# A change to a kernel

A Trainium2 kernel in Tile for eight cores. Each change is traced through the code before it is run; then its result is given, and at the end why.

## The inputs

From the reference program:

~~~python
D_MODEL = 1024
BATCH = 1
SEQ = 512
DEPTH = 1
CHUNK = 64
N_META = 16
D_CONV = D_MODEL // 4
CONV_WIDTH = 31
N_Q_HEADS = 8
N_KV_HEADS = 2
HEAD_DIM = 64
D_ATTN = N_Q_HEADS * HEAD_DIM
D_KV = N_KV_HEADS * HEAD_DIM
WINDOW = 128
N_PREV_CHUNKS = WINDOW // CHUNK - 1
N_HGRN_HEADS = 4
HGRN_DIM = 64
D_HGRN = N_HGRN_HEADS * HGRN_DIM
D_MIX = D_CONV + D_ATTN + D_HGRN
IN_SPLITS = (2 * D_CONV, D_ATTN, D_KV, D_KV, D_HGRN, D_HGRN, D_HGRN, D_HGRN)
D_IN_PROJ = 2 * D_CONV + D_ATTN + 2 * D_KV + 4 * D_HGRN
N_GROUPS = 4
EXPERTS_PER_GROUP = 8
N_EXPERTS = N_GROUPS * EXPERTS_PER_GROUP
TOP_K = 2
D_EXPERT = D_MODEL // 4
EPS = 1e-6
kernel_name = "hymba_chunked_conv_swa_hgrn2_hmoe"
_drawn_inputs = setup_float32
def setup_float32(seed: int = 0) -> dict:
    key = jax.random.key(0)
    ks = jax.random.split(key, 24)
    def n(k, shape, scale):
        return scale * jax.random.normal(k, shape, jnp.float32)
    return {
        "x": n(ks[0], (BATCH, SEQ, D_MODEL), 1.0),
        "meta_tokens": n(ks[1], (N_META, D_MODEL), 1.0),
        "mix_norm": 1.0 + n(ks[2], (DEPTH, D_MODEL), 0.02),
        "w_in": n(ks[3], (DEPTH, D_MODEL, D_IN_PROJ), D_MODEL ** -0.5),
        "conv_dw_w": n(ks[4], (DEPTH, CONV_WIDTH, D_CONV), CONV_WIDTH ** -0.5),
        "conv_dw_b": n(ks[5], (DEPTH, D_CONV), 0.02),
        "conv_ln_g": 1.0 + n(ks[6], (DEPTH, D_CONV), 0.02),
        "conv_ln_b": n(ks[7], (DEPTH, D_CONV), 0.02),
        "attn_sinks": n(ks[8], (DEPTH, N_Q_HEADS), 0.5),
        "hgrn_lb_logits": n(ks[9], (DEPTH, D_HGRN), 0.5),
        "hgrn_norm_g": 1.0 + n(ks[10], (DEPTH, D_HGRN), 0.02),
        "w_out": n(ks[11], (DEPTH, D_MIX, D_MODEL), D_MIX ** -0.5),
        "ffn_norm": 1.0 + n(ks[12], (DEPTH, D_MODEL), 0.02),
        "w_router_group": n(ks[13], (DEPTH, D_MODEL, N_GROUPS), D_MODEL ** -0.5),
        "b_router_group": n(ks[14], (DEPTH, N_GROUPS), 0.01),
        "w_router_expert": n(ks[15], (DEPTH, D_MODEL, N_EXPERTS), D_MODEL ** -0.5),
        "b_router_expert": n(ks[16], (DEPTH, N_EXPERTS), 0.01),
        "w_exp_gate": n(ks[17], (DEPTH, N_EXPERTS, D_MODEL, D_EXPERT), D_MODEL ** -0.5),
        "w_exp_up": n(ks[18], (DEPTH, N_EXPERTS, D_MODEL, D_EXPERT), D_MODEL ** -0.5),
        "w_exp_down": n(ks[19], (DEPTH, N_EXPERTS, D_EXPERT, D_MODEL), D_EXPERT ** -0.5),
        "final_norm": 1.0 + n(ks[20], (D_MODEL,), 0.02),
    }
def setup_float32(seed=0):
    import zlib
    import numpy as np
    out = dict(_drawn_inputs(seed))
    spreads = {}
    factors = {'conv_ln_g': 9.369,
     'conv_ln_b': 3.949,
     'attn_sinks': 15.319,
     'hgrn_norm_g': 11.845,
     'b_router_group': 11.442,
     'b_router_expert': 12.745,
     'final_norm': 8.67,
     'ffn_norm': 2.673}
    for name, (base, spread) in spreads.items():
        noise = np.random.default_rng([zlib.crc32(name.encode()), seed]).standard_normal(out[name].shape)
        drawn = base * np.exp(spread * noise) if base else spread * noise
        out[name] = __import__('jax').numpy.asarray(drawn.astype(out[name].dtype))
    for name, factor in factors.items():
        out[name] = (out[name] * factor).astype(out[name].dtype)
    return out
def setup_inputs():
    return {k: jnp.asarray(v).astype(jnp.bfloat16) for k, v in setup_float32(0).items()}
~~~

## The kernel

This version passes the check below. Parts that the changes do not touch are left out, as marked.

~~~python
import numpy as np
import ml_dtypes
import concourse.tile as tile
import concourse.bass as bass
from concourse import mybir
BF = mybir.dt.bfloat16
F32 = mybir.dt.float32
I32 = mybir.dt.int32
U8 = mybir.dt.uint8
ALU = mybir.AluOpType
AF = mybir.ActivationFunctionType
AX = mybir.AxisListType
G8 = [list(range(8))]
EPS = 1e-6
C = 96
# ... lines 16 to 18 left out
def _consts():
    bf = ml_dtypes.bfloat16
    r = np.arange(128)
    ident = np.eye(128)
# ... lines 23 to 31 left out
    dist = np.full((128, 4, 208), 1.0e9, np.float32)
    for j in range(4):
        for rr in range(128):
            qc = 2 * j + rr // 64
            qpos = 16 + 128 * j + rr
            kk = 128 * j - 64 + np.arange(192)
# ... lines 38 to 41 left out
    masks = np.zeros((128, 6, 128), np.uint8)
    for li, m in enumerate((0, 1, 2, 4, 8, 16)):
# ... lines 44 to 53 left out
def kernel(tc, ins, outs):
# ... lines 55 to 59 left out
    eye_d = nc.inline_tensor(np.eye(8, dtype=np.float32), name="eye_const")
    slope_d = nc.inline_tensor(np.array([[-8.0 * 2.0 ** -(i + 1)] for i in range(8)], np.float32), name="slope_const")
    V, S, P, T = nc.vector, nc.scalar, nc.gpsimd, nc.tensor
    def dbg(name, ap):
# ... lines 64 to 71 stand in the diff
            return pp.tile([128, n], dt, name=name, tag="b", bufs=4)
        def ph(name):
            return pp.tile([128, 2, 512], F32, name=name, tag="h", bufs=2)
        pid = nc.sync.partition_id()
        oth = pid + 1 - 2 * (pid % 2)
        half = pid // 2
        quad = pid // 4
        D_ = nc.sync.dma_start
        xt = st([128, 5, 1024], BF, "xt")
        x = ins["x"]
        for a in range(4):
            S.dma_start(out=xt[:, a, :], in_=x[0, a * 128:(a + 1) * 128, :])
        S.dma_start(out=xt[0:16, 4, :], in_=ins["meta_tokens"][:, :])
        NCB = 128 * 3 + 32 + C + 64
        cb = st([128, NCB], BF, "cb")
        D_(out=cb[:], in_=cb_d[:, :])
        ident, lt, pqb, i4 = cb[:, 0:128], cb[:, 128:256], cb[:, 256:384], cb[:, 384:416]
        iota1 = cb[:, 416:416 + C]
# ... lines 90 to 95 stand in the diff
            D_(out=wt[:, :, col0:col0 + n], in_=w_in[0, :, bass.ds(start, n)].rearrange("(k p) c -> p k c", p=128))
        ldw(0, 64, half * 64 + 1280)
        ldw(64, 64, half * 64 + 1536)
        ldw(128, 32, pid * 32 + 256)
        ldw(160, 32, pid * 32)
        ldw(192, 32, pid * 32 + 1792)
        ldw(224, 32, oth * 32 + 1792)
        ldw(256, 32, pid * 32 + 2048)
        ldw(288, 64, quad * 64 + 1152)
        ldw(352, 64, pid * 64 + 512)
# ... lines 106 to 109 left out
        D_(out=cwn[0:7], in_=cdw[0, 0:28, bass.ds(pid * 32, 32)].rearrange("(m j) c -> m j c", j=4))
        D_(out=cwn[7:8, 0:3, :], in_=cdw[0, 28:31, bass.ds(pid * 32, 32)].rearrange("(m j) c -> m j c", m=1))
        masks = st([128, 6, 128], U8, "masks")
        D_(out=masks[:], in_=mask_d[:, :].rearrange("p (l t) -> p l t", l=6))
        dist = st([128, 4, 208], F32, "dist")
        D_(out=dist[:], in_=dist_d[:, :].rearrange("p (j t) -> p j t", j=4))
        oh8 = st([128, 8], F32, "oh8")
        D_(out=oh8[:], in_=eye_d[bass.ds(pid, 1), :].to_broadcast([128, 8]))
        slope = st([128, 1], F32, "slope")
        D_(out=slope[:], in_=slope_d[bass.ds(pid, 1), :].to_broadcast([128, 1]))
        sink_b = st([128, 1], BF, "sink_b")
        D_(out=sink_b[:], in_=ins["attn_sinks"][0:1, bass.ds(pid, 1)].to_broadcast([128, 1]))
        ngb = st([128, 32], BF, "ngb")
        D_(out=ngb[:], in_=ins["hgrn_norm_g"][0:1, bass.ds(pid * 32, 32)].to_broadcast([128, 32]))
        cvb = st([64, 3, 256], BF, "cvb")
        D_(out=cvb[:, 0, :], in_=ins["conv_dw_b"][0:1, :].to_broadcast([64, 256]))
        D_(out=cvb[:, 1, :], in_=ins["conv_ln_g"][0:1, :].to_broadcast([64, 256]))
        D_(out=cvb[:, 2, :], in_=ins["conv_ln_b"][0:1, :].to_broadcast([64, 256]))
        wo = st([128, 8, 1024], BF, "wo")
        w_out = ins["w_out"]
        D_(out=wo[:, 0:2, :], in_=w_out[0, 0:256, :].rearrange("(k p) n -> p k n", p=128))
        for r in range(8):
# ... lines 132 to 140 stand in the diff
            D_(out=gffn[32 * q:32 * q + 32, :], in_=ins["ffn_norm"][0:1, cs].to_broadcast([32, 256]))
            D_(out=gfin[32 * q:32 * q + 32, :], in_=ins["final_norm"][cs].rearrange("(o d) -> o d", o=1).to_broadcast([32, 256]))
# ... lines 143 to 171 stand in the diff
        P.memset(pTp[:], 0.0)
        pTm = st([128, 512], BF, "pTm")
        P.memset(pTm[:], 0.0)
        Hs = st([128, 2, 544], BF, "Hs")
        P.memset(Hs[:], 0.0)
        identf = st([128, 128], F32, "identf")
        V.tensor_copy(identf[:], ident)
        pqf = st([128, 128], F32, "pqf")
        P.tensor_copy(pqf[:], pqb)
        xTb = st([128, 8, 528], BF, "xTb")
        gmp = pb("gmp", 8, BF)
        T.transpose(gmp[:, 0:8], gm8[:], ident[0:8, 0:8])
# ... lines 184 to 209 stand in the diff
        rsp = ph("rsp")
        for (b, c0, a, n) in ((0, 0, 4, 16), (0, 16, 0, 128), (0, 144, 1, 128), (1, 0, 2, 128), (1, 128, 3, 128)):
            T.matmul(rsp[:, b, c0:c0 + n], rst[:, a:a + 1].to_broadcast([128, 128]), identf[:, 0:n], start=True, stop=True)
        rsH = st([128, 272], F32, "rsH")
        S.activation(rsH[0:64, :], rsp[0:64, 0, 0:272], AF.Copy, scale=0.5)
# ... lines 215 to 236 stand in the diff
        projH(pq_, 0, 64, False, True)
        uf = st([128, 272], F32, "uf")
        V.tensor_mul(uf[:], pf[:, 0:272], rsH[:])
        tf = st([128, 272], F32, "tf")
        S.activation(tf[:], uf[:], AF.Tanh)
        f = st([128, 272], F32, "f")
        V.tensor_scalar(f[:], tf[:], 0.5, 0.5, ALU.mult, ALU.add)
        kk = st([128, 272], F32, "kk")
        V.tensor_scalar(kk[:], tf[:], -0.5, 0.5, ALU.mult, ALU.add)
# ... lines 246 to 253 left out
        while m < 256:
            nb = 256 // (2 * m)
            fv = Fs[m].rearrange("p (n h) -> p n h", h=2)
# ... lines 257 to 260 left out
        Km = st([128, 16], F32, "Km")
# ... lines 262 to 264 left out
        while m < 16:
            nb = 16 // (2 * m)
            kv = Km[:].rearrange("p (n h m) -> p n h m", h=2, m=m)
            fv = Fm.rearrange("p (n h) -> p n h", h=2)
# ... lines 269 to 275 left out
        P.tensor_copy(Fsh[64:128, :], Fs[256][0:64, :])
        P.tensor_scalar(Km[64:128, :], Km[64:128, :], Fsh[64:128, :], None, ALU.mult)
        def small_level(li, kt, qt):
            pl = ph("pl")
            for H in range(2):
                hs = slice(64 * H, 64 * H + 64)
                for b2 in range(2):
# ... lines 283 to 302 stand in the diff
                    hs = slice(64 * H, 64 * H + 64)
                    if m == 32:
                        for b2 in range(2):
                            for i in (0, 2):
                                c = b2 * 128 + i * 32
                                T.matmul(pl[32 * i:32 * i + 32, H, b2 * 32:b2 * 32 + 32], K[hs, c:c + 32], Q[hs, c + 32:c + 64], start=True, stop=True, tile_position=(64 * H, 32 * i))
                    elif m == 64:
                        for b2 in range(2):
# ... lines 311 to 341 stand in the diff
        V.tensor_copy(cw[:], cwp[:, 0:8])
        cwd = st([128, 8, 32], BF, "cwd")
        for m in range(8):
            V.tensor_scalar(cwd[:, m, :], i4, cw[:, m:m + 1], None, ALU.mult)
        pC = pb("pC")
# ... lines 347 to 351 left out
        for H in range(2):
            c0 = 0 if H == 0 else 16
            V.tensor_mul(uC[64 * H:64 * H + 64, c0:], pC[64 * H:64 * H + 64, c0:272], rsH[64 * H:64 * H + 64, c0:])
            rows = slice(64 * H + 32, 64 * H + 64)
            S.activation(tC[rows, c0:], uC[64 * H:64 * H + 32, c0:], AF.Tanh)
            V.scalar_tensor_tensor(hC[rows, c0:], tC[rows, c0:], 1.0, uC[rows, c0:], ALU.add, ALU.mult)
            S.copy(chl[rows, 0, c0:], hC[rows, c0:])
            V.tensor_sub(chl[rows, 1, c0:], hC[rows, c0:], chl[rows, 0, c0:])
            for j in range(4):
# ... lines 361 to 366 stand in the diff
            for h in range(2):
                for m in range(8):
                    lv = Hs[:, h, 4 * m + b:4 * m + b + 509:4]
                    T.matmul(pcv[:, b * 32:b * 32 + 32], lv, cwd[:, m, :], start=(i == 0), stop=(i == 15))
                    i += 1
        csend = st([128, 4, 32], F32, "csend")
        V.tensor_copy(csend[:].rearrange("p b c -> p (b c)"), pcv[:, 0:128])
        crecv = st([64, 8, 32], F32, "crecv")
# ... lines 375 to 439 stand in the diff
        for j in range(4):
            T.transpose(pT[:, j * 128:(j + 1) * 128], pr[:, j, 64:192], ident)
            if j > 0:
                T.transpose(pT2[64:128, j * 128:(j + 1) * 128], pr[:, j, 0:64], ident, tile_position=(0, 64))
            T.transpose(pT2[0:16, j * 128:(j + 1) * 128], pr[:, j, 192:208], ident, tile_position=(0, 0))
        S.copy(pTs[:], pT[:])
# ... lines 446 to 448 left out
        po = pb("po")
        for j in range(4):
            sl = slice(j * 128, (j + 1) * 128)
            T.matmul(po[0:64, sl], vb[:, j, :], pTs[:, sl], start=True, stop=False)
            if j > 0:
                T.matmul(po[0:64, sl], vb[:, j - 1, :], pTp[:, sl], start=False, stop=False)
            T.matmul(po[0:64, sl], vb[:, 4, :], pTm[:, sl], start=False, stop=True)
        S.copy(asend[:], po[0:64, :])
        dbg("asend", asend[:])
        Ya = st([128, 4, 64], BF, "Ya")
        with tc.collective(replica_groups=G8, shared_outs=[Ya[:]], sems=1) as cc:
            inc = cc.remote_dma_broadcast_einops(Ya[:], asend[:], remote_sem=cc.sems[0], rearrange="R (c p) (S t) -> S (R p) c t", sizes=dict(c=4, t=64))
            cc.wait_inc(cc.sems[0], inc, acquire=[Ya[:]])
# ... lines 462 to 474 stand in the diff
        S.activation(osq[:], oh[:, 0:256], AF.Square)
        hr = st([128, 4], F32, "hr")
        V.tensor_reduce(hr[:], osq[:].rearrange("p (b e) -> p b e", b=4), AX.X, ALU.add)
        V.tensor_scalar(hr[:], hr[:], 1.0 / 64, EPS, ALU.mult, ALU.add)
        P.tensor_tensor(hr[:], hr[:], negh[:, 0:4], ALU.pow)
        V.tensor_tensor(gg[:], gg[:], hr[:].unsqueeze(2).to_broadcast([128, 4, 32]), ALU.mult)
        yh = st([128, 4, 32], F32, "yh")
        V.tensor_tensor(yh[:], gg[:], oh[:, 0:256].rearrange("p (b e) -> p b e", b=4)[:, :, 0:32], ALU.mult)
        dbg("yh", yh[:].rearrange("p b e -> p (b e)"))
        yb = st([128, 4, 2, 32], BF, "yb")
        S.copy(yb[:, :, 0, :], yh[:])
        V.tensor_sub(yb[:, :, 1, :], yh[:], yb[:, :, 0, :])
        pyt = pb("pyt", 512, BF)
        for tb in range(4):
            T.transpose(pyt[0:64, tb * 128:(tb + 1) * 128], yb[:, tb].rearrange("p h e -> p (h e)"), ident)
        hsend = st([64, 512], BF, "hsend")
        V.tensor_copy(hsend[:], pyt[0:64, :])
        Yh = st([128, 4, 64], BF, "Yh")
# ... lines 493 to 498 stand in the diff
        z = st([64, 256], F32, "z")
        V.tensor_add(z[:], crecv[:].rearrange("p r c -> p (r c)"), cvf[:, 0, :])
        bst = st([64, 6], F32, "bst")
# ... lines 502 to 505 left out
        V.tensor_scalar(rv[:], mv[:, 1:2], EPS, None, ALU.add)
        P.tensor_tensor(rv[:], rv[:], negh[0:64, 0:1], ALU.pow)
        V.tensor_scalar(z[:], z[:], mv[:, 0:1], rv[:], ALU.subtract, ALU.mult)
# ... lines 509 to 517 left out
        for h_ in range(2):
# ... lines 519 to 536 left out
        jk = st([128, 256], F32, "jk")
        jk2 = st([128, 256], F32, "jk2")
        def rowscale(hj, name, n):
            s_ = st([128, n], F32, "s_" + name)
            for i, hp in enumerate(hj):
                if i == 0:
                    S.activation(jk[:], hp, AF.Square, accum_out=s_[:, i:i + 1])
                else:
                    V.scalar_tensor_tensor(jk2[:], hp, 1.0, hp, ALU.mult, ALU.mult, accum_out=s_[:, i:i + 1])
            pS = pb("ps_" + name, 64)
            T.matmul(pS[:, 0:n], pqf[:], s_[:], start=True, stop=True)
            r_ = st([128, n], F32, "r_" + name)
# ... lines 549 to 568 stand in the diff
                    T.transpose(xtp[:, (fb * 2 + j) * 128:(fb * 2 + j + 1) * 128], src[:, j, fb * 128:(fb + 1) * 128], ident)
            for fb in range(2):
                (S.copy if fb == 0 else V.tensor_copy)(xT[:, 2 * hl + fb].rearrange("p q j t -> p j q t"),
# ... lines 572 to 584 stand in the diff
        pen = st([64, 4], F32, "pen")
        V.tensor_scalar(pen[:], lg[:, 0:4], gmx[:], -1.0e30, ALU.is_lt, ALU.mult)
        ngm = st([64, 1], F32, "ngm")
        V.tensor_scalar(ngm[:], gmx[:], -1.0, None, ALU.mult)
        eg = st([64, 4], F32, "eg")
        gs = st([64, 1], F32, "gs")
        S.activation(eg[:], lg[:, 0:4], AF.Exp, bias=ngm[:], accum_out=gs[:])
        le = st([64, 32], F32, "le")
        V.tensor_tensor(le[:].rearrange("p (g e) -> p g e", g=4), lg[:, 4:36].rearrange("p (g e) -> p g e", g=4),
# ... lines 594 to 603 left out
        V.scalar_tensor_tensor(dn[:], e2[:], 1.0, gs[:], ALU.add, ALU.mult)
        V.reciprocal(dn[:], dn[:])
        ms2 = st([64, 32], F32, "ms2")
        V.tensor_scalar(ms2[:], le[:], top[:, 1:2], dn[:], ALU.is_ge, ALU.mult)
        cs_ = st([64, 32], BF, "cs_")
        V.tensor_mul(cs_[:], ee[:], ms2[:])
        dbg("comb", ee[:])
        cw8 = st([128, 4, 32], BF, "cw8")
# ... lines 612 to 617 stand in the diff
        V.tensor_reduce(w[:], wsel[:], AX.X, ALU.add)
        mk = st([128, 16], BF, "mk")
        V.tensor_scalar(mk[:], w[:], 0.0, None, ALU.is_gt)
        pc = pb("pc", 64)
        T.matmul(pc[:, 0:16], lt, mk[:], start=True, stop=False, skip_group_check=True)
        for s_ in range(1, 4):
            T.matmul(pc[:, 4 * s_:16], ones_b[:], mk[:, 0:16 - 4 * s_], start=False, stop=(s_ == 3), skip_group_check=True)
        pos = st([128, 16], F32, "pos")
        V.scalar_tensor_tensor(pos[:], pc[:, 0:16], 1.0, mk[:], ALU.add, ALU.mult)
# ... lines 627 to 629 left out
        NS = 4 * C
        sel = st([128, 4, NS], BF, "sel")
        XgT = st([128, 8, NS], BF, "XgT")
        cT = st([128, 3, 4, 128], BF, "cT")
        wsl = st([128, 3], F32, "wsl")
        Yg = st([128, 3, 1024], BF, "Yg")
        act = st([128, 4, 2, C], BF, "act")
        tg = st([128, 4, 2 * C], F32, "tg")
        sgl = st([128, 4, 2 * C], F32, "sgl")
        part = st([128, 4, 1024], BF, "part")
# ... lines 640 to 647 left out
        for gp in range(2):
            for k in range(8):
                pg = pb("pg")
                for a in range(4):
                    lv = X[:, (k // 2) * 2 + a % 2, (a // 2) * 256 + (k % 2) * 128:(a // 2) * 256 + (k % 2) * 128 + 128]
# ... lines 653 to 679 left out
        pws = pb("pws", 64)
# ... lines 681 to 684 left out
        for i in range(3):
            pt = pb("pct2", 512, BF)
            for a in range(4):
# ... lines 688 to 697 stand in the diff
                    for n in range(2):
                        pq2 = pb("pq2")
                        for i in range(3):
                            T.matmul(pq2[:], cT[:, i, a, :], Yg[:, i, n * 512:(n + 1) * 512], start=(i == 0), stop=(i == 2))
                        evac(part[:, a, n * 512:(n + 1) * 512], pq2[:])
                incs.append(cc.remote_dma_broadcast_einops(Z[j][:].rearrange("p a f -> p (a f)"), part[:, 2 * j:2 * j + 2, :].rearrange("p a f -> p (a f)"),
                                                           remote_sem=cc.sems[j], rearrange="R (S p) f -> S (R p) f"))
            incs2 = []
            for j in range(2):
                cc.wait_inc(cc.sems[j], incs[j], acquire=[Z[j][:]])
                pz = pb("pz", 256)
                for q_ in range(4):
                    for a2 in range(2):
                        T.matmul(pz[32 * q_:32 * q_ + 32, :], sa[:, a2, :], Z[j][:, a2, q_ * 256:(q_ + 1) * 256], start=(a2 == 0), stop=(a2 == 1), tile_position=(0, 32 * q_), skip_group_check=True)
# ... lines 712 to 720 stand in the diff
                        in_=fin[j][16 * r:16 * r + 16].rearrange("p (q a) f -> p q a f", a=2))
~~~

## The check

Each version is built for the chip and then run in the instruction-level simulator with its race detector on. The run must end, and the outputs must be finite and agree with the reference within bounds. A version can fail by a data race, a semaphore race, a deadlock, NaN or inf, wrong values, a read of memory that it has not written, or a refusal by the build. The simulator fills memory that was never written with NaN and refuses most reads of bytes that still belong to an earlier tile. Tile gives a tile its slot at its first write; tiles of one tag take their slots in the order in which the code first writes them, while other ready work may be reordered; a deadlock over slots is found when the kernel is built. The race detector takes semaphore waits and drains, with what follows from them, as order. Queue order serves between TensorE's matmuls and transposes, except in the row-tile case below; on another engine it does not order a compute instruction's write after an earlier compute instruction's read, whatever the distance. It also counts as data races, when nothing orders them, two engines on one PSUM bank and 32-partition quadrant, reads included; two matmuls from different row tiles of one tiling mode into one bank and quadrant; and two Pool instructions in which different Q7 cores both read or both write the same 16 partitions, the cores being counted from each operand's start partition. A wait on an engine's compute instruction covers its earlier compute instructions. Most reads of SBUF or PSUM bytes last written under another tensor's name are refused, padding included.

## Change 1, to the kernel above

~~~diff
--- before.py
+++ after.py
@@ -64,8 +64,8 @@
         if DBG is not None:
             DBG(nc, name, ap)
     with tc.sbuf_pool(name="sb", bufs=1) as sb, tc.psum_pool(name="ps", bufs=1) as pp:
-        shared = {"X": "s1", "xTb": "s1", "part": "s2", "whi": "s2", "XgT": "s3", "xt": "s3", "Yg": "s4", "wt": "s4", "Z0": "s5", "wlo": "s5",
-                  "tg": "s6", "dist": "s6", "sgl": "s7", "sm": "s7", "sqv": "s8", "E256": "s8", "sqj": "s9", "xn": "s9"}
+        shared = {"X": "s1", "fin_": "s1", "xTb": "s1", "part": "s2", "whi": "s2", "XgT": "s3", "xt": "s3", "Yg": "s4", "wt": "s4", "Z0": "s5", "wlo": "s5",
+                  "tg": "s6", "dist": "s6", "sgl": "s7", "sm": "s7", "jk": "s9", "sqj": "s9"}
         def st(shape, dt, name):
             return sb.tile(shape, dt, name=name, tag=shared.get(name, name))
         def pb(name, n=512, dt=F32):
@@ -90,6 +90,8 @@
         sa = cb[:, 416 + C:480 + C].rearrange("p (a t) -> p a t", a=2)
         gm8 = st([8, 128], BF, "gm8")
         D_(out=gm8[:], in_=ins["mix_norm"][0, :].rearrange("(k p) -> k p", p=128))
+        gf8 = st([8, 128], BF, "gf8")
+        D_(out=gf8[:], in_=ins["ffn_norm"][0, :].rearrange("(k p) -> k p", p=128))
         w_in = ins["w_in"]
         wt = st([128, 8, 480], BF, "wt")
         def ldw(col0, n, start):
@@ -132,9 +134,23 @@
             D_(out=wo[16 * r:16 * r + 16, 2:6, :], in_=w_out[0, 256 + 64 * r:320 + 64 * r, :].rearrange("(c p) n -> p c n", p=16))
         for r in range(8):
             D_(out=wo[16 * r:16 * r + 16, 6:8, :], in_=w_out[0, 768 + 32 * r:800 + 32 * r, :].rearrange("(c p) n -> p c n", p=16))
+        wgu = st([128, 4, 8, 512], BF, "wgu")
+        wdn = st([128, 4, 2, 1024], BF, "wdn")
+        def load_expert(g, after=None):
+            if after is not None:
+                P.tensor_copy(wgu[0:1, g, 0, 0:1], after)
+                P.tensor_copy(wgu[0:1, g, 0, 256:257], after)
+                P.tensor_copy(wdn[0:1, g, 0, 0:1], after)
+            D_(out=wgu[:, g, :, 0:256], in_=ins["w_exp_gate"][0, bass.ds(pid + 8 * g, 1), :, :].rearrange("e (k p) f -> p (e k) f", p=128))
+            D_(out=wgu[:, g, :, 256:512], in_=ins["w_exp_up"][0, bass.ds(pid + 8 * g, 1), :, :].rearrange("e (k p) f -> p (e k) f", p=128))
+            D_(out=wdn[:, g], in_=ins["w_exp_down"][0, bass.ds(pid + 8 * g, 1), :, :].rearrange("e (k p) f -> p (e k) f", p=128))
+        load_expert(0)
         x_own = st([128, 2, 256], BF, "x_own")
         gffn = st([128, 256], BF, "gffn")
         gfin = st([128, 256], BF, "gfin")
+        wr = st([128, 8, 36], BF, "wr")
+        D_(out=wr[:, :, 0:4], in_=ins["w_router_group"][0].rearrange("(k p) e -> p k e", p=128))
+        D_(out=wr[:, :, 4:36], in_=ins["w_router_expert"][0].rearrange("(k p) e -> p k e", p=128))
         for q in range(4):
             cs = slice(256 * q, 256 * q + 256)
             D_(out=x_own[32 * q:32 * q + 32, :, :], in_=x[0, bass.ds(pid * 64, 64), cs].rearrange("(j t) f -> t j f", j=2))
@@ -143,29 +159,33 @@
         rb_b = st([64, 36], BF, "rb_b")
         D_(out=rb_b[:, 0:4], in_=ins["b_router_group"][0:1, :].to_broadcast([64, 4]))
         D_(out=rb_b[:, 4:36], in_=ins["b_router_expert"][0:1, :].to_broadcast([64, 32]))
-        wr = st([128, 8, 36], BF, "wr")
-        D_(out=wr[:, :, 0:4], in_=ins["w_router_group"][0].rearrange("(k p) e -> p k e", p=128))
-        D_(out=wr[:, :, 4:36], in_=ins["w_router_expert"][0].rearrange("(k p) e -> p k e", p=128))
-        wgu = st([128, 4, 8, 512], BF, "wgu")
-        wdn = st([128, 4, 2, 1024], BF, "wdn")
-        for g in range(4):
-            D_(out=wgu[:, g, :, 0:256], in_=ins["w_exp_gate"][0, bass.ds(pid + 8 * g, 1), :, :].rearrange("e (k p) f -> p (e k) f", p=128))
-            D_(out=wgu[:, g, :, 256:512], in_=ins["w_exp_up"][0, bass.ds(pid + 8 * g, 1), :, :].rearrange("e (k p) f -> p (e k) f", p=128))
-            D_(out=wdn[:, g], in_=ins["w_exp_down"][0, bass.ds(pid + 8 * g, 1), :, :].rearrange("e (k p) f -> p (e k) f", p=128))
+        load_expert(1)
         ones_b = st([128, 128], BF, "ones_b")
         V.memset(ones_b[:], 1.0)
         negh = st([128, 5], F32, "negh")
         V.memset(negh[:], -0.5)
         ss = st([128, 5], F32, "ss")
         V.memset(ss[:], 1.0)
-        AT = st([128, 4, 128], F32, "AT")
-        P.memset(AT[:], 0.0)
+        warm = st([128, 512], BF, "warm")
+        V.memset(warm[:], 0.0)
+        wps = ph("wps")
+        for i in range(9):
+            T.matmul(wps[:, 0, :], ones_b[:], warm[:], start=True, stop=True)
+        ATh = st([128, 4, 128], BF, "ATh")
+        ATl = st([128, 4, 128], BF, "ATl")
+        P.memset(ATh[:], 0.0)
+        P.memset(ATl[:], 0.0)
         D = st([128, 4, 32], F32, "D")
         P.memset(D[:], 0.0)
-        EM = st([128, 512], F32, "EM")
-        P.memset(EM[:], 0.0)
+        EMh = st([128, 512], BF, "EMh")
+        EMl = st([128, 512], BF, "EMl")
+        P.memset(EMh[:], 0.0)
+        P.memset(EMl[:], 0.0)
         iv = st([128, 5, 64], F32, "iv")
-        P.memset(iv[:, 4, :], 0.0)
+        ivh = st([128, 5, 64], BF, "ivh")
+        ivl = st([128, 5, 64], BF, "ivl")
+        P.memset(ivh[:, 4, :], 0.0)
+        P.memset(ivl[:, 4, :], 0.0)
         vb = st([128, 5, 64], BF, "vb")
         P.memset(vb[:, 4, :], 0.0)
         pTp = st([128, 512], BF, "pTp")
@@ -184,26 +204,22 @@
         gmix = st([128, 8], F32, "gmix")
         V.tensor_copy(gmix[:], gmp[:, 0:8])
         sqj = st([128, 1024], BF, "sqj")
-        sqv = st([128, 1024], BF, "sqv")
-        for k in range(8):
-            xp = pb("xp", 528, BF)
-            T.transpose(xp[:, 0:16], xt[0:16, 4, k * 128:(k + 1) * 128], ident[0:16, 0:16])
-            for a in range(4):
-                T.transpose(xp[:, 16 + a * 128:144 + a * 128], xt[:, a, k * 128:(k + 1) * 128], ident)
-            (V.tensor_copy if k % 2 == 0 else S.copy)(xTb[:, k, :], xp[:])
-        for a in range(5):
+        for a in (0, 1, 2, 3, 4):
             M = 128 if a < 4 else 16
-            if a in (0, 2, 4):
-                S.activation(sqj[0:M], xt[0:M, a, :], AF.Square, accum_out=ss[0:M, a:a + 1])
-            else:
-                V.scalar_tensor_tensor(sqv[0:M], xt[0:M, a, :], 1.0, xt[0:M, a, :], ALU.mult, ALU.mult, accum_out=ss[0:M, a:a + 1])
+            c0 = 16 + 128 * a if a < 4 else 0
+            xp = pb("xp", 1024, BF)
+            for k in range(8):
+                T.transpose(xp[:, k * M:(k + 1) * M], xt[0:M, a, k * 128:(k + 1) * 128], ident[0:M, 0:M])
+            V.tensor_copy(xTb[:, :, c0:c0 + M], xp[:, 0:8 * M].rearrange("p (k t) -> p k t", k=8))
+            S.activation(sqj[0:M], xt[0:M, a, :], AF.Square, accum_out=ss[0:M, a:a + 1])
         whi = st([128, 8, 480], BF, "whi")
         wlo = st([128, 8, 288], BF, "wlo")
-        for (c0, c1, l1) in ((0, 128, 128), (128, 480, 288)):
+        def scale_w(c0, c1, l1, eng):
             for k in range(8):
                 V.tensor_scalar(whi[:, k, c0:c1], wt[:, k, c0:c1], gmix[:, k:k + 1], None, ALU.mult)
             for k in range(8):
-                V.scalar_tensor_tensor(wlo[:, k, c0:l1], wt[:, k, c0:l1], gmix[:, k:k + 1], whi[:, k, c0:l1], ALU.mult, ALU.subtract)
+                eng.scalar_tensor_tensor(wlo[:, k, c0:l1], wt[:, k, c0:l1], gmix[:, k:k + 1], whi[:, k, c0:l1], ALU.mult, ALU.subtract)
+        scale_w(0, 128, 128, V)
         V.tensor_scalar(ss[:], ss[:], 1.0 / 1024, EPS, ALU.mult, ALU.add)
         rst = st([128, 5], F32, "rst")
         P.tensor_tensor(rst[:], ss[:], negh[:], ALU.pow)
@@ -215,22 +231,21 @@
         S.activation(rsH[64:128, 0:16], rsp[64:128, 0, 0:16], AF.Copy, scale=0.5)
         S.activation(rsH[64:128, 16:272], rsp[64:128, 1, 0:256], AF.Copy, scale=0.5)
         rsF = st([128, 528], F32, "rsF")
-        V.tensor_copy(rsF[:, 0:272], rsp[:, 0, 0:272])
-        V.tensor_copy(rsF[:, 272:528], rsp[:, 1, 0:256])
+        S.copy(rsF[64:128, 0:272], rsp[64:128, 0, 0:272])
+        S.copy(rsF[64:128, 272:528], rsp[64:128, 1, 0:256])
+        scale_w(128, 480, 288, V)
         def projH(pt, c0, c1, meta_dup, tok_only):
             n = c1 - c0
-            for H in range(2):
-                i = 0
-                for w_ in (whi, wlo):
-                    for k in range(8):
-                        st_, sp_ = i == 0, i == 15
-                        lo_c = 0 if (H == 0 and not tok_only) else 16 + 256 * H
-                        hi_c = 272 + 256 * H
-                        d0 = 0 if (H == 0 and not tok_only) else 16
-                        T.matmul(pt[64 * H:64 * H + n, d0:272], w_[:, k, c0:c1], xTb[:, k, lo_c:hi_c], start=st_, stop=sp_, tile_position=(0, 64 * H), skip_group_check=True)
-                        if meta_dup and H == 1:
-                            T.matmul(pt[64:64 + n, 0:16], w_[:, k, c0:c1], xTb[:, k, 0:16], start=False, stop=sp_, tile_position=(0, 64), skip_group_check=True)
-                        i += 1
+            i = 0
+            for w_ in (whi, wlo):
+                for k in range(8):
+                    for H in range(2):
+                        m0 = H == 0 and not tok_only
+                        T.matmul(pt[64 * H:64 * H + n, 0 if m0 else 16:272], w_[:, k, c0:c1], xTb[:, k, 0 if m0 else 16 + 256 * H:272 + 256 * H],
+                                 start=(i == 0), stop=(i == 15), tile_position=(0, 64 * H), skip_group_check=True)
+                    if meta_dup:
+                        T.matmul(pt[64:64 + n, 0:16], w_[:, k, c0:c1], xTb[:, k, 0:16], start=False, stop=(i == 15), tile_position=(0, 64), skip_group_check=True)
+                    i += 1
         pf = pb("pf")
         projH(pf, 64, 128, True, False)
         pq_ = pb("pq")
@@ -283,20 +298,29 @@
                     for i in range(4):
                         c = b2 * 128 + i * 32
                         T.matmul(pl[32 * i:32 * i + 32, H, b2 * 32:b2 * 32 + 32], kt[hs, c:c + 32], qt[hs, c:c + 32], start=True, stop=True, tile_position=(64 * H, 32 * i))
-            V.copy_predicated(D[:].rearrange("p (h b) t -> p h (b t)", h=2), masks[:, li, :].rearrange("p (h t) -> p h t", h=2), pl[:, :, 0:64])
-        Q = st([128, 256], F32, "Q")
-        K = st([128, 256], F32, "K")
-        E128 = st([128, 2, 128], F32, "E128")
-        E256 = st([128, 2, 256], F32, "E256")
+            return lambda: V.copy_predicated(D[:].rearrange("p (h b) t -> p h (b t)", h=2), masks[:, li, :].rearrange("p (h t) -> p h t", h=2), pl[:, :, 0:64])
+        def split(hi_, lo_, src):
+            S.copy(hi_, src)
+            V.tensor_sub(lo_, src, hi_)
+        Qs = [st([128, 256], F32, "Q%d" % i) for i in range(3)]
+        Ks = [st([128, 256], F32, "K%d" % i) for i in range(3)]
+        E128 = [st([128, 2, 128], BF, "E128%d" % i) for i in range(2)]
+        E256 = [st([128, 2, 256], BF, "E256%d" % i) for i in range(2)]
         K2 = st([128, 256], F32, "K2")
-        small_level(0, kk[:, 16:272], q[:])
-        V.tensor_mul(Q[:], q[:], f[:, 16:272])
-        S.copy(K[:], kk[:, 16:272])
-        m = 1
+        late = [small_level(0, kk[:, 16:272], q[:])]
+        V.tensor_mul(Qs[0][:], q[:], f[:, 16:272])
+        Q, K = Qs[0][:], kk[:, 16:272]
+        m, li = 1, 0
         while m <= 128:
             nb = 256 // (2 * m)
             if m <= 16:
-                small_level({1: 1, 2: 2, 4: 3, 8: 4, 16: 5}[m], K[:], Q[:])
+                now = [small_level({1: 1, 2: 2, 4: 3, 8: 4, 16: 5}[m], K, Q)]
+                if m == 16:
+                    def diag():
+                        for i in range(4):
+                            bl = slice(32 * i, 32 * i + 32)
+                            split(ATh[bl, :, bl], ATl[bl, :, bl], D[bl, :, :])
+                    now.append(diag)
             else:
                 pl = ph("pl")
                 for H in range(2):
@@ -311,31 +335,43 @@
                             T.matmul(pl[0:64, H, b2 * 64:b2 * 64 + 64], K[hs, b2 * 128:b2 * 128 + 64], Q[hs, b2 * 128 + 64:b2 * 128 + 128], start=True, stop=True, tile_position=(64 * H, 0))
                     else:
                         T.matmul(pl[:, H, 0:128], K[hs, 0:128], Q[hs, 128:256], start=True, stop=True, tile_position=(64 * H, 0))
-                if m == 32:
-                    for i in (0, 2):
-                        S.copy(AT[32 * i:32 * i + 32, :, 32 * i + 32:32 * i + 64].rearrange("p (h b) t -> p h b t", h=2),
-                               pl[32 * i:32 * i + 32, :, 0:64].rearrange("p h (b t) -> p h b t", b=2))
-                elif m == 64:
-                    S.copy(AT[0:64, :, 64:128].rearrange("p (h b) t -> p h b t", h=2), pl[0:64, :, 0:128].rearrange("p h (b t) -> p h b t", b=2))
-                else:
-                    S.copy(E128[:], pl[:, :, 0:128])
-            qv = Q[:].rearrange("p (n h m) -> p n h m", h=2, m=m)
-            kv = K[:].rearrange("p (n h m) -> p n h m", h=2, m=m)
+                def store(m=m, pl=pl):
+                    if m == 32:
+                        for i in (0, 2):
+                            r_, c_ = slice(32 * i, 32 * i + 32), slice(32 * i + 32, 32 * i + 64)
+                            split(ATh[r_, :, c_].rearrange("p (h b) t -> p h b t", h=2), ATl[r_, :, c_].rearrange("p (h b) t -> p h b t", h=2),
+                                  pl[r_, :, 0:64].rearrange("p h (b t) -> p h b t", b=2))
+                    elif m == 64:
+                        split(ATh[0:64, :, 64:128].rearrange("p (h b) t -> p h b t", h=2), ATl[0:64, :, 64:128].rearrange("p (h b) t -> p h b t", h=2),
+                              pl[0:64, :, 0:128].rearrange("p h (b t) -> p h b t", b=2))
+                    else:
+                        split(E128[0][:], E128[1][:], pl[:, :, 0:128])
+                now = [store]
+            li += 1
+            Qn, Kn = Qs[li % 3][:], Ks[li % 3][:]
+            def vw(ap):
+                return ap.rearrange("p (n h m) -> p n h m", h=2, m=m)
             fv = Fs[m].rearrange("p (n h) -> p n h", h=2)
-            V.tensor_mul(qv[:, :, 1, :], qv[:, :, 1, :], fv[:, :, 0:1].to_broadcast([128, nb, m]))
-            V.tensor_mul(kv[:, :, 0, :], kv[:, :, 0, :], fv[:, :, 1:2].to_broadcast([128, nb, m]))
+            S.copy(vw(Qn)[:, :, 0, :], vw(Q)[:, :, 0, :])
+            V.tensor_mul(vw(Qn)[:, :, 1, :], vw(Q)[:, :, 1, :], fv[:, :, 0:1].to_broadcast([128, nb, m]))
+            V.tensor_mul(vw(Kn)[:, :, 0, :], vw(K)[:, :, 0, :], fv[:, :, 1:2].to_broadcast([128, nb, m]))
+            P.tensor_copy(vw(Kn)[:, :, 1, :], vw(K)[:, :, 1, :])
+            Q, K = Qn, Kn
+            for fn in late:
+                fn()
+            late = now
             m *= 2
         V.tensor_copy(K2[64:128, :], K[0:64, :])
+        pl = ph("plm")
+        T.matmul(pl[0:16, 0, 0:256], Km[0:64, :], Q[0:64, :], start=True, stop=True, tile_position=(0, 0))
+        T.matmul(pl[0:16, 1, 0:256], Km[64:128, :], Q[64:128, :], start=True, stop=True, tile_position=(64, 0))
+        split(EMh[0:16, :].rearrange("p (h t) -> p h t", h=2), EMl[0:16, :].rearrange("p (h t) -> p h t", h=2), pl[0:16, :, 0:256])
+        for fn in late:
+            fn()
         pl = ph("pl256")
         for sb_ in range(2):
             T.matmul(pl[:, sb_, 0:256], K2[64:128, sb_ * 128:sb_ * 128 + 128], Q[64:128, :], start=True, stop=True, tile_position=(64, 0))
-        S.copy(E256[:], pl[:, :, 0:256])
-        pl = ph("plm")
-        T.matmul(pl[0:16, 0, 0:256], Km[0:64, :], Q[0:64, :], start=True, stop=True, tile_position=(0, 0))
-        T.matmul(pl[0:16, 1, 0:256], Km[64:128, :], Q[64:128, :], start=True, stop=True, tile_position=(64, 0))
-        V.tensor_copy(EM[0:16, :].rearrange("p (h t) -> p h t", h=2), pl[0:16, :, 0:256])
-        for i in range(4):
-            (V.tensor_copy if i % 2 == 0 else S.copy)(AT[32 * i:32 * i + 32, :, 32 * i:32 * i + 32], D[32 * i:32 * i + 32, :, :])
+        split(E256[0][:], E256[1][:], pl[:, :, 0:256])
         cwp = pb("cwp", 8, BF)
         T.transpose(cwp[:, 0:8], cwn[:].rearrange("p j c -> p (j c)"), ident[0:8, 0:8])
         cw = st([128, 8], F32, "cw")
@@ -361,6 +397,68 @@
                 eng = P if j == 3 else V
                 d0 = (14 if H == 0 else 286) - j
                 eng.tensor_copy(Hs[32 * j:32 * j + 32, :, d0:d0 + 272 - c0], chl[rows, :, c0:])
+        sk = st([128, 1], F32, "sk")
+        V.tensor_copy(sk[:], sink_b[:])
+        sink8 = st([128, 1], F32, "sink8")
+        V.tensor_scalar(sink8[:], sk[:], 8.0, None, ALU.mult)
+        V.tensor_scalar(dist[:], dist[:], slope[:], None, ALU.mult)
+        pA = pb("pA")
+        pAm = pb("pAm", 64)
+        for k in range(8):
+            T.matmul(pA[:], whi[:, k, 352:480], xTb[:, k, 16:528], start=(k == 0), stop=(k == 7))
+        for k in range(8):
+            T.matmul(pAm[:, 0:16], whi[:, k, 352:480], xTb[:, k, 0:16], start=(k == 0), stop=(k == 7))
+        qa = st([64, 512], BF, "qa")
+        ka = st([64, 528], BF, "ka")
+        S.copy(qa[:], pA[0:64, :])
+        V.tensor_mul(ka[:, 0:512], pA[64:128, :], rsF[64:128, 16:528])
+        V.tensor_mul(ka[:, 512:528], pAm[64:128, 0:16], rsF[64:128, 0:16])
+        gg = st([128, 4, 32], F32, "gg")
+        ug = st([128, 4, 32], F32, "ug")
+        for a in (4, 0, 1, 2, 3):
+            pv = pb("pv")
+            M = 128 if a < 4 else 16
+            c0 = 16 + a * 128 if a < 4 else 0
+            for k in range(8):
+                lv = xTb[:, k, c0:c0 + M]
+                T.matmul(pv[0:M, 0:160], lv, whi[:, k, 192:352], start=(k == 0), stop=(k == 7), skip_group_check=True)
+                if k < 7:
+                    T.matmul(pv[0:M, 0:96], lv, wlo[:, k, 192:288], start=False, stop=False, skip_group_check=True)
+                if k == 6:
+                    T.matmul(pv[0:M, 0:96], xTb[:, 7, c0:c0 + M], wlo[:, 7, 192:288], start=False, stop=False, skip_group_check=True)
+            V.tensor_scalar(iv[0:M, a, :], pv[0:M, 0:64], rst[0:M, a:a + 1], None, ALU.mult)
+            S.activation(ivh[0:M, a, :], pv[0:M, 0:64], AF.Copy, scale=rst[0:M, a:a + 1])
+            P.tensor_sub(ivl[0:M, a, :], iv[0:M, a, :], ivh[0:M, a, :])
+            S.activation(vb[0:M, a, :], pv[0:M, 96:160], AF.Copy, scale=rst[0:M, a:a + 1])
+            if a < 4:
+                V.tensor_scalar(ug[:, a, :], pv[:, 64:96], rst[:, a:a + 1], 0.5, ALU.mult, ALU.mult)
+        S.activation(gg[:], ug[:], AF.Tanh)
+        V.scalar_tensor_tensor(gg[:], gg[:], 1.0, ug[:], ALU.add, ALU.mult)
+        V.tensor_tensor(gg[:], gg[:], ngb[:].unsqueeze(1).to_broadcast([128, 4, 32]), ALU.mult)
+        sm = st([128, 4, 208], F32, "sm")
+        for j in range(4):
+            sp = pb("sp", 208)
+            lo_k = 0 if j == 0 else 128 * j - 64
+            c0 = 64 if j == 0 else 0
+            if j == 0:
+                T.matmul(sp[:, 0:64], qa[:, 0:128], ka[:, 0:64], start=True, stop=True)
+            T.matmul(sp[:, c0:192], qa[:, j * 128:(j + 1) * 128], ka[:, lo_k:128 * j + 128], start=True, stop=True)
+            T.matmul(sp[:, 192:208], qa[:, j * 128:(j + 1) * 128], ka[:, 512:528], start=True, stop=True)
+            V.scalar_tensor_tensor(sm[:, j, :], sp[:, 0:208], rst[:, j:j + 1], dist[:, j, :], ALU.mult, ALU.add)
+        mx = st([128, 4], F32, "mx")
+        V.tensor_reduce(mx[:], sm[:], AX.X, ALU.max)
+        V.tensor_scalar(mx[:], mx[:], sink8[:], -0.125, ALU.max, ALU.mult)
+        pr = st([128, 4, 208], BF, "pr")
+        den = st([128, 4], F32, "den")
+        for j in range(4):
+            S.activation(pr[:, j, :], sm[:, j, :], AF.Exp, bias=mx[:, j:j + 1], scale=0.125, accum_out=den[:, j:j + 1])
+        esk = st([128, 4], F32, "esk")
+        S.activation(esk[:], mx[:], AF.Exp, bias=sk[:])
+        V.tensor_add(den[:], den[:], esk[:])
+        rden = st([128, 4], F32, "rden")
+        V.reciprocal(rden[:], den[:])
+        for j in range(4):
+            V.tensor_scalar(pr[:, j, :], pr[:, j, :], rden[:, j:j + 1], None, ALU.mult)
         pcv = pb("pcv")
         for b in range(4):
             i = 0
@@ -375,65 +473,6 @@
         with tc.collective(replica_groups=G8, shared_outs=[crecv[:]], sems=1) as cc:
             inc = cc.remote_dma_broadcast_einops(crecv[:], csend[:], remote_sem=cc.sems[0], rearrange="R (S p) b c -> S (p b) R c", sizes=dict(b=4))
             cc.wait_inc(cc.sems[0], inc, acquire=[crecv[:]])
-        gg = st([128, 4, 32], F32, "gg")
-        ug = st([128, 4, 32], F32, "ug")
-        for a in (4, 0, 1, 2, 3):
-            pv = pb("pv")
-            M = 128 if a < 4 else 16
-            c0 = 16 + a * 128 if a < 4 else 0
-            for k in range(8):
-                lv = xTb[:, k, c0:c0 + M]
-                T.matmul(pv[0:M, 0:160], lv, whi[:, k, 192:352], start=(k == 0), stop=(k == 7), skip_group_check=True)
-                if k < 7:
-                    T.matmul(pv[0:M, 0:96], lv, wlo[:, k, 192:288], start=False, stop=False, skip_group_check=True)
-                if k == 6:
-                    T.matmul(pv[0:M, 0:96], xTb[:, 7, c0:c0 + M], wlo[:, 7, 192:288], start=False, stop=False, skip_group_check=True)
-            V.tensor_scalar(iv[0:M, a, :], pv[0:M, 0:64], rst[0:M, a:a + 1], None, ALU.mult)
-            S.activation(vb[0:M, a, :], pv[0:M, 96:160], AF.Copy, scale=rst[0:M, a:a + 1])
-            if a < 4:
-                V.tensor_scalar(ug[:, a, :], pv[:, 64:96], rst[:, a:a + 1], 0.5, ALU.mult, ALU.mult)
-        S.activation(gg[:], ug[:], AF.Tanh)
-        V.scalar_tensor_tensor(gg[:], gg[:], 1.0, ug[:], ALU.add, ALU.mult)
-        V.tensor_tensor(gg[:], gg[:], ngb[:].unsqueeze(1).to_broadcast([128, 4, 32]), ALU.mult)
-        sk = st([128, 1], F32, "sk")
-        V.tensor_copy(sk[:], sink_b[:])
-        sink8 = st([128, 1], F32, "sink8")
-        V.tensor_scalar(sink8[:], sk[:], 8.0, None, ALU.mult)
-        pA = pb("pA")
-        pAm = pb("pAm", 64)
-        for k in range(8):
-            T.matmul(pA[:], whi[:, k, 352:480], xTb[:, k, 16:528], start=(k == 0), stop=(k == 7))
-        for k in range(8):
-            T.matmul(pAm[:, 0:16], whi[:, k, 352:480], xTb[:, k, 0:16], start=(k == 0), stop=(k == 7))
-        qa = st([64, 512], BF, "qa")
-        ka = st([64, 528], BF, "ka")
-        V.tensor_mul(qa[:], pA[0:64, :], rsF[0:64, 16:528])
-        V.tensor_mul(ka[:, 0:512], pA[64:128, :], rsF[64:128, 16:528])
-        V.tensor_mul(ka[:, 512:528], pAm[64:128, 0:16], rsF[64:128, 0:16])
-        sm = st([128, 4, 208], F32, "sm")
-        for j in range(4):
-            sp = pb("sp", 208)
-            lo_k = 0 if j == 0 else 128 * j - 64
-            c0 = 64 if j == 0 else 0
-            if j == 0:
-                T.matmul(sp[:, 0:64], qa[:, 0:128], ka[:, 0:64], start=True, stop=True)
-            T.matmul(sp[:, c0:192], qa[:, j * 128:(j + 1) * 128], ka[:, lo_k:128 * j + 128], start=True, stop=True)
-            T.matmul(sp[:, 192:208], qa[:, j * 128:(j + 1) * 128], ka[:, 512:528], start=True, stop=True)
-            V.scalar_tensor_tensor(sm[:, j, :], dist[:, j, :], slope[:], sp[:, 0:208], ALU.mult, ALU.add)
-        mx = st([128, 4], F32, "mx")
-        V.tensor_reduce(mx[:], sm[:], AX.X, ALU.max)
-        V.tensor_scalar(mx[:], mx[:], sink8[:], -0.125, ALU.max, ALU.mult)
-        pr = st([128, 4, 208], BF, "pr")
-        den = st([128, 4], F32, "den")
-        for j in range(4):
-            S.activation(pr[:, j, :], sm[:, j, :], AF.Exp, bias=mx[:, j:j + 1], scale=0.125, accum_out=den[:, j:j + 1])
-        esk = st([128, 4], F32, "esk")
-        S.activation(esk[:], mx[:], AF.Exp, bias=sk[:])
-        V.tensor_add(den[:], den[:], esk[:])
-        rden = st([128, 4], F32, "rden")
-        V.reciprocal(rden[:], den[:])
-        for j in range(4):
-            V.tensor_scalar(pr[:, j, :], pr[:, j, :], rden[:, j:j + 1], None, ALU.mult)
         pT = pb("pT", 512, BF)
         pT2 = pb("pT2", 512, BF)
         pTs = st([128, 512], BF, "pTs")
@@ -462,13 +501,16 @@
         oh = pb("oh")
         for tb in range(4):
             sl = slice(tb * 64, tb * 64 + 64)
-            ops = [(AT[:, tb, :], iv[:, tb, :])]
+            ops = []
+            def three(h_, l_, c_):
+                ops.extend([(h_, ivh[:, c_, :]), (h_, ivl[:, c_, :]), (l_, ivh[:, c_, :])])
+            three(ATh[:, tb, :], ATl[:, tb, :], tb)
+            three(EMh[:, tb * 128:(tb + 1) * 128], EMl[:, tb * 128:(tb + 1) * 128], 4)
             if tb % 2 == 1:
-                ops.append((E128[:, tb // 2, :], iv[:, tb - 1, :]))
+                three(E128[0][:, tb // 2, :], E128[1][:, tb // 2, :], tb - 1)
             if tb >= 2:
                 for s in range(2):
-                    ops.append((E256[:, s, (tb - 2) * 128:(tb - 1) * 128], iv[:, s, :]))
-            ops.append((EM[:, tb * 128:(tb + 1) * 128], iv[:, 4, :]))
+                    three(E256[0][:, s, (tb - 2) * 128:(tb - 1) * 128], E256[1][:, s, (tb - 2) * 128:(tb - 1) * 128], s)
             for i, (l_, r_) in enumerate(ops):
                 T.matmul(oh[:, sl], l_, r_, start=(i == 0), stop=(i == len(ops) - 1))
         osq = st([128, 256], F32, "osq")
@@ -493,6 +535,7 @@
         with tc.collective(replica_groups=G8, shared_outs=[Yh[:]], sems=1) as cc:
             inc = cc.remote_dma_broadcast_einops(Yh[:], hsend[:], remote_sem=cc.sems[0], rearrange="R (c p) (S t) -> S (R p) c t", sizes=dict(c=4, t=64))
             cc.wait_inc(cc.sems[0], inc, acquire=[Yh[:]])
+        load_expert(2, Yh[0:1, 0, 0:1])
         cvf = st([64, 3, 256], F32, "cvf")
         S.copy(cvf[:, 0, :], cvb[:, 0, :])
         S.activation(cvf[:, 1:3, :], cvb[:, 1:3, :], AF.Copy, scale=0.5)
@@ -549,20 +592,41 @@
             V.tensor_scalar(r_[:], pS[:, 0:n], 1.0 / 1024, EPS, ALU.mult, ALU.add)
             P.tensor_tensor(r_[:], r_[:], negh[:, 0:n], ALU.pow)
             return r_
-        r2 = rowscale([h[:, 0, :], h[:, 1, :]], "ffn", 2)
-        xn = st([128, 2, 256], F32, "xn")
+        gfp = pb("gfp", 8, BF)
+        T.transpose(gfp[:, 0:8], gf8[:], ident[0:8, 0:8])
+        gfc = st([128, 8], F32, "gfc")
+        V.tensor_copy(gfc[:], gfp[:, 0:8])
+        wrh = st([128, 8, 36], BF, "wrh")
+        wrf = st([128, 8, 36], F32, "wrf")
+        wrl = st([128, 8, 36], BF, "wrl")
+        V.tensor_tensor(wrf[:], wr[:], gfc[:].unsqueeze(2).to_broadcast([128, 8, 36]), ALU.mult)
+        V.tensor_copy(wrh[:], wrf[:])
+        V.tensor_sub(wrl[:], wrf[:], wrh[:])
+        hh = st([128, 2, 256], BF, "hh")
+        hl_ = st([128, 2, 256], BF, "hl_")
+        S.copy(hh[:], h[:])
+        V.tensor_sub(hl_[:], h[:], hh[:])
+        s2 = st([128, 2], F32, "s2")
+        for j in range(2):
+            S.activation(jk[:], h[:, j, :], AF.Square, accum_out=s2[:, j:j + 1])
+        pS = pb("pS", 64)
+        T.matmul(pS[:, 0:2], pqf[:], s2[:], start=True, stop=True)
+        for j in range(2):
+            T.matmul(pS[32 * j:32 * j + 32, 2:3], pqf[:, 0:32], s2[:, j:j + 1], start=True, stop=True, tile_position=(0, 32 * j), skip_group_check=True)
+        r2 = st([128, 3], F32, "r2")
+        V.memset(r2[:], 1.0)
+        V.tensor_scalar(r2[:, 0:2], pS[:, 0:2], 1.0 / 1024, EPS, ALU.mult, ALU.add)
+        V.tensor_scalar(r2[0:64, 2:3], pS[0:64, 2:3], 1.0 / 1024, EPS, ALU.mult, ALU.add)
+        P.tensor_tensor(r2[:], r2[:], negh[:, 0:3], ALU.pow)
         xs = st([128, 2, 256], BF, "xs")
-        xl = st([128, 2, 256], BF, "xl")
         for j in range(2):
-            V.scalar_tensor_tensor(xn[:, j, :], h[:, j, :], r2[:, j:j + 1], gffn[:], ALU.mult, ALU.mult)
-        S.copy(xs[:], xn[:])
-        V.tensor_sub(xl[:], xn[:], xs[:])
+            V.scalar_tensor_tensor(xs[:, j, :], h[:, j, :], r2[:, j:j + 1], gffn[:], ALU.mult, ALU.mult)
         X = st([128, 8, 512], BF, "X")
         with tc.collective(replica_groups=G8, shared_outs=[X[:]], sems=1) as cc:
             inc = cc.remote_dma_broadcast_einops(X[:], xs[:].rearrange("p j f -> p (j f)"), remote_sem=cc.sems[0], repeat="R (x p) f -> S (R p) x f", sizes=dict(x=8))
             cc.wait_inc(cc.sems[0], inc, acquire=[X[:]])
         xT = st([128, 4, 4, 2, 32], BF, "xT")
-        for hl, src in ((0, xs), (1, xl)):
+        for hl, src in ((0, hh), (1, hl_)):
             xtp = pb("xtp", 512, BF)
             for fb in range(2):
                 for j in range(2):
@@ -572,13 +636,13 @@
                                                        xtp[:, fb * 256:(fb + 1) * 256].rearrange("p (j q t) -> p j q t", j=2, q=4))
         prt = pb("prt", 64)
         i = 0
-        for hl in range(2):
+        for hl, wr_ in ((0, wrh), (0, wrl), (1, wrh)):
             for fb in range(2):
                 for q_ in range(4):
-                    T.matmul(prt[0:64, 0:36], xT[:, 2 * hl + fb, q_].rearrange("p j t -> p (j t)"), wr[:, q_ * 2 + fb, :], start=(i == 0), stop=(i == 15))
+                    T.matmul(prt[0:64, 0:36], xT[:, 2 * hl + fb, q_].rearrange("p j t -> p (j t)"), wr_[:, q_ * 2 + fb, :], start=(i == 0), stop=(i == 23))
                     i += 1
         lg = st([64, 36], F32, "lg")
-        V.tensor_add(lg[:], prt[0:64, 0:36], rb_b[:])
+        V.scalar_tensor_tensor(lg[:], prt[0:64, 0:36], r2[0:64, 2:3], rb_b[:], ALU.mult, ALU.add)
         dbg("lg", lg[:])
         gmx = st([64, 1], F32, "gmx")
         V.tensor_reduce(gmx[:], lg[:, 0:4], AX.X, ALU.max)
@@ -612,6 +676,7 @@
         with tc.collective(replica_groups=G8, shared_outs=[cw8[:]], sems=1) as cc:
             inc = cc.remote_dma_broadcast_einops(cw8[:], cs_[:], remote_sem=cc.sems[0], repeat="R (a p) f -> S (R p) a f", sizes=dict(a=4))
             cc.wait_inc(cc.sems[0], inc, acquire=[cw8[:]])
+        load_expert(3, cw8[0:1, 0, 0:1])
         wsel = st([128, 16, 8], F32, "wsel")
         V.tensor_tensor(wsel[:], cw8[:].rearrange("p a (g c) -> p (a g) c", g=4), oh8[:].unsqueeze(1).to_broadcast([128, 16, 8]), ALU.mult)
         w = st([128, 16], F32, "w")
@@ -688,10 +753,11 @@
                 T.transpose(pt[:, a * 128:(a + 1) * 128], sel[:, a, i * 128:(i + 1) * 128], ident)
             S.activation(cT[:, i].rearrange("p a t -> p (a t)"), pt[:], AF.Copy, scale=wsl[:, i:i + 1])
         Z = [st([128, 2, 1024], BF, "Z%d" % j) for j in range(2)]
-        fin = [st([128, 8, 256], BF, "fin%d" % j) for j in range(2)]
+        fin_ = st([128, 2, 8, 256], BF, "fin_")
+        fin = [fin_[:, j] for j in range(2)]
         fo = [st([128, 256], BF, "fo%d" % j) for j in range(2)]
         h2_ = [st([128, 256], F32, "h2_%d" % j) for j in range(2)]
-        with tc.collective(replica_groups=G8, shared_outs=[Z[0][:], Z[1][:], fin[0][:], fin[1][:]], sems=4) as cc:
+        with tc.collective(replica_groups=G8, shared_outs=[Z[0][:], Z[1][:], fin_[:]], sems=4) as cc:
             incs = []
             for j in range(2):
                 for a in (2 * j, 2 * j + 1):
@@ -712,9 +778,9 @@
                 V.tensor_add(h2_[j][:], pz[:], h[:, j, :])
                 r3 = rowscale([h2_[j][:]], "fin%d" % j, 1)
                 V.scalar_tensor_tensor(fo[j][:], h2_[j][:], r3[:], gfin[:], ALU.mult, ALU.mult)
-                incs2.append(cc.remote_dma_broadcast_einops(fin[j][:], fo[j][:], remote_sem=cc.sems[2 + j], repeat="R (x p) f -> S (R p) x f", sizes=dict(x=8)))
+                incs2.append(cc.remote_dma_broadcast_einops(fin[j], fo[j][:], remote_sem=cc.sems[2 + j], repeat="R (x p) f -> S (R p) x f", sizes=dict(x=8)))
             for j in range(2):
-                cc.wait_inc(cc.sems[2 + j], incs2[j], acquire=[fin[j][:]])
+                cc.wait_inc(cc.sems[2 + j], incs2[j], acquire=[fin[j]])
                 for r in range(8):
                     (nc.sync if r % 2 == 0 else nc.scalar).dma_start(
                         out=outs[0][0][64 * r + 32 * j:64 * r + 32 * j + 32, :].rearrange("(a p) (q f) -> p q a f", a=2, q=4),
~~~

### Trace

1. The hunks, in order.
 - Tag map: `fin_` joins s1, `jk` joins s9; `sqv`, `E256` and `xn` leave it.
 - `gf8` is loaded; `wgu`/`wdn` loads become `load_expert(0..3)`, with `wr` loaded earlier.
 - `warm` and `wps` (PSUM tag h) are added; `AT`, `EM`, `iv` gain bf16 high/low pairs.
 - The `xt` transposes become one bank per token block; `scale_w` is split; `rsF` is written on rows 64:128 only; `projH` is reordered.
 - The level loop: `Qs`, `Ks` (three each), pairs `E128`, `E256`, delayed evacuations `late`, and the tail with `K2`, `plm`, `pl256`.
 - The attention block moves before the conv collective; `qa` is unscaled, `dist` is scaled in place.
 - `oh` uses `three`; router weights are prescaled; `X` is still sent; `fin_` replaces `fin0`/`fin1`.

2. Tag s1. First writes in code order are `xTb`, then `X`, then `fin_`. Sizes are 8*528*2 = 8448, 8*512*2 = 8192 and 2*8*256*2 = 8192 bytes. `X` is last read by the gather `lv = X[:, ...]`, before the collective holding `fin_`. Could a peer write `fin_` while `X` is live here? `shared_outs=[Z[0][:], Z[1][:], fin_[:]]` declares it as an output of that collective, as `Z0` over `wlo` is declared. No printed later read of `X` follows it.

3. Tag s9. `sqj` (2048 bytes) is written in the five-trip square loop; `jk` first at `S.activation(jk[:], h[:, j, :], ...)`. `sqj` has no reader after its loop, so the slot is free.

4. `load_expert(2, Yh[0:1, 0, 0:1])`. The three Pool copies write single elements of `wgu` and `wdn` for g = 2; the three loads then overwrite the whole ranges, so nothing stale survives. Operands are SBUF bf16, legal on Pool. For g = 0 and 1 `after` is None and only the DMAs run.

5. PSUM transposes: `pb("xp", 1024, BF)` is 2048 bytes, one bank. For a = 0, M = 128, columns run to 1024; for a = 4, M = 16, columns run to 128. The evacuation reads `xp[:, 0:8 * M]`, exactly what was written.

6. `rsF` rows 0:64 are unwritten. Who reads them? The `qa` multiply is gone (`S.copy(qa[:], pA[0:64, :])`); both `ka` products take rows 64:128. The missing query scale reappears as `rst[:, j:j + 1]` on `sp`, while `dist` has already been multiplied by `slope`. The score is the same.

7. `projH`: at i = 0 the H = 1 matmul has start set on rows 64 and up, columns 16:272; the Trainium skill's PSUM page says that this clears the bits of the whole bank in those quadrants. The following `pt[64:64 + n, 0:16]` with start=False therefore overwrites on its first trip and adds later. H = 0 lies in other quadrants.

8. PSUM tag h has two slots. The sequence is `wps`, `rsp`, pl(0), pl(1), pl(2) and so on. Trip m = 1 writes pl(1), then `for fn in late` evacuates pl(0). Trip m = 2 can then give pl(2) that slot. At m = 32, `late` runs level 16's predicated copy and then `diag`, so `D` is complete when split. At m = 128 the late call stores m = 64; `plm` takes its slot, then the m = 128 store runs, then `pl256` takes that one. `store` binds `m` and `pl` by default arguments, and the small-level lambda closes over its own call's `pl`. No cycle in PSUM.

9. SBUF names in the level loop. `Ks = [st([128, 256], F32, "K%d" % i) for i in range(3)]` yields names K0, K1, K2. Three lines later stands `K2 = st([128, 256], F32, "K2")`. `st` passes `tag=shared.get(name, name)`; "K2" is not in `shared`, so both tiles get tag "K2", and the pool has `bufs=1`. Does `Ks[2]` still live when `K2` is first written?

10. Run `li`: it starts at 0 and is incremented once per trip. m = 1 gives li = 1, `Kn = Ks[1]`; m = 2 gives li = 2, `Ks[2]`; m = 4 gives li = 3, `Ks[0]`; m = 8, 16, 32, 64 give 1, 2, 0, 1; m = 128 gives li = 8, 8 % 3 = 2, so `K` leaves the loop as `Ks[2][:]`.

11. The next line is `V.tensor_copy(K2[64:128, :], K[0:64, :])`. Its output is the first write of the tile `K2`, which must get the only slot of tag "K2". That slot belongs to `Ks[2]`, which is released only after all its accessors, and this copy reads `Ks[2][0:64]`. The copy waits for a release that waits for the copy. No reordering helps: one instruction needs both tiles in one slot. `Qs` names Q0 to Q2 and the E128/E256 pairs meet no other printed name.

12. Could a repeated name be refused instead? The kernel already reuses names such as `ph("pl")` at every level, in PSUM, so a shared name and tag means slot sharing there. On these lines the SBUF pool shares by tag in the same way.

13. Space: `fin0`/`fin1` (8192 bytes) and the s8 slot of 2048 go; `Q0..Q2`, `K0`, `K1` replace two tiles (+3072), and the `E256` pair (2048), `ivh`/`ivl` (1280), `warm` (1024), `hh`/`hl_` less `xl`, and the router copies stay within roughly what was freed. No space refusal is indicated.

14. Router part: 3*2*4 = 24 matmuls, matching `stop=(i == 23)`. `r2` is filled with 1.0 before `P.tensor_tensor(r2[:], ...)`, and `pS` column 2 is written for rows 0:64, exactly those read. The `iv` pair for a = 4 is zeroed by `P.memset(ivh[:, 4, :], 0.0)` and its twin before rows 0:16 are filled.

15. Weighing: one fault stands, the tag "K2" held by `Ks[2]` while the copy that reads it must place the new `K2`. It is certain on every schedule and is met at scheduling time, before any simulated instruction. The forecast is a slot deadlock found by the build.

Verdict before the run: it deadlocks (chance of passing: 3 in 100).

### Result

The version deadlocked.

~~~text
concourse.bass_interp.DeadlockException: Deadlock detected!
Tile K2_485 (needed by I-658, InstTensorCopy from kernel.py::364) is waiting for a slot of tag 'K2' (without tag= or offset=, a tile's tag is its name) of pool 'sb' (bufs=1); all of that tag's slots are held by K2_480.
If the tiles on a line above must be live at the same time, raise bufs= for their tag or give some of them another tag.
Core 0, ins I-667, InstMatmult from kernel.py::373 deadlocked waiting for instruction I-658, InstTensorCopy from kernel.py::364 to complete in instruction I-667
Core 0, ins I-668, InstMatmult from kernel.py::373 deadlocked waiting for instruction I-658, InstTensorCopy from kernel.py::364 to complete in instruction I-668
Core 0, ins I-668, InstMatmult from kernel.py::373 deadlocked waiting for instruction I-667, InstMatmult from kernel.py::373 to start in instruction I-668
Core 0, ins I-669, InstTensorCopy from kernel.py::303 deadlocked waiting for instruction I-667, InstMatmult from kernel.py::373 to complete in instruction I-669
Core 0, ins I-669, InstTensorCopy from kernel.py::303 deadlocked waiting for instruction I-668, InstMatmult from kernel.py::373 to complete in instruction I-669
Core 0, ins I-670, InstTensorTensor from kernel.py::304 deadlocked waiting for instruction I-667, InstMatmult from kernel.py::373 to complete in instruction I-670
Core 0, ins I-670, InstTensorTensor from kernel.py::304 deadlocked waiting for instruction I-669, InstTensorCopy from kernel.py::303 to complete in instruction I-670
Core 0, ins I-670, InstTensorTensor from kernel.py::304 deadlocked waiting for instruction I-668, InstMatmult from kernel.py::373 to complete in instruction I-670
Core 0, ins I-1048, InstMatmult from kernel.py::515 deadlocked waiting for instruction I-669, InstTensorCopy from kernel.py::303 to complete in instruction I-1048
Core 0, ins I-1049, InstMatmult from kernel.py::515 deadlocked waiting for instruction I-669, In
~~~

## Trying a fix

Steps 9 to 11 found it: K2_480 is `Ks[2]`, K2_485 the copy's output, I-658 the tail's `tensor_copy`. `Ks[0]`, last read in trip m = 64, can serve as `K2` without new space. Likewise, tile name "s2" meets tag s2 of `whi`/`part`; rename it.

~~~diff
--- before.py
+++ after.py
@@ -307,5 +307,5 @@
         E128 = [st([128, 2, 128], BF, "E128%d" % i) for i in range(2)]
         E256 = [st([128, 2, 256], BF, "E256%d" % i) for i in range(2)]
-        K2 = st([128, 256], F32, "K2")
+        K2 = Ks[0]
         late = [small_level(0, kk[:, 16:272], q[:])]
         V.tensor_mul(Qs[0][:], q[:], f[:, 16:272])
@@ -607,5 +607,5 @@
         S.copy(hh[:], h[:])
         V.tensor_sub(hl_[:], h[:], hh[:])
-        s2 = st([128, 2], F32, "s2")
+        s2 = st([128, 2], F32, "s2_ffn")
         for j in range(2):
             S.activation(jk[:], h[:, j, :], AF.Square, accum_out=s2[:, j:j + 1])
~~~

The tail copy now reads `Ks[2]` and writes `Ks[0]`, two tags, so no slot waits for itself. `Ks[0]` was last filled in trip m = 32 and last read in m = 64; Tile orders the overwrite after those reads. No further 1024-byte slot is asked for, and the renamed statistic adds only a small one. The weight lies on faults the deadlock hid: left-out readers of `rsF` rows 0:64, collectives, or router rounding against the bounds. Chance of passing: 81 in 100.

The patched version passed the check.

The pass confirms that source and destination of the tail copy now lie in different slots, and that the feared hidden faults do not stop the check; the patched version was not run on a chip. It cures the fault. The copy now also waits for trip m = 64's matmuls on `Ks[0]`, a wait that a separately named tile would not need. No run tested the "s2" rename alone; the printed uses of `whi`, `s2` and `part` follow one another, so that sharing looks harmless.

## Why change 1 failed

The deciding rule, one slot per tag at `bufs=1` with a tile's tag being its name, comes from `st`, the pool line and the message. Before the change the tiles were named "K" and "K2", two tags, so the same tail copy read one slot and wrote another.

On a chip. The build stops while the instructions are being ordered, so no program exists and nothing reaches a chip.

The trace in hindsight. The forecast was right. Steps 9 to 11 decided it and hold: the name clash, the `li` count ending at 8 % 3 = 2, and the copy that needs two tiles in one slot. The message confirms the clash and the waiting copy; the `li` count is read from the code. The message also settles step 12's doubt: the repeated name shares the slot and is not refused. The space estimate (step 13), the tag `h` order (step 8) and the s1 reuse (step 2) are supported by the patched version, which keeps those parts and asks for no further 1024-byte slot. Steps 2 and 13 leaned partly on left-out lines. The trace passed over a second meeting of a name with a tag, the tile named "s2" and the tag of `whi` and `part`; the failing run's message does not report it.

To carry over. When a change makes tiles in a loop with formatted names and the tag defaults to the name, write out every generated name and compare it with the pool's other names and its explicit tags; at `bufs=1`, an instruction that makes the first write of one tile and reads an earlier tile of the same tag waits for its own source's slot. Sharing the tag brings no such deadlock where the earlier tile's last use does not need the later tile, directly, through other work or through a fixed order.
